# A change to a kernel

A Trainium2 kernel in raw Bass. Each change is traced through the code before it is run; then its result is given, and at the end why.

## The inputs

From the reference program:

~~~python
D_MODEL = 1024
BATCH = 1
SEQ = 256
DEPTH = 2
HEAD_DIM = 64
ROPE_THETA = 10000.0
EPS = 1e-6
Q_BLOCK = 128
A_HEADS = 4
MOBA_BLOCK = 256
MOBA_TOPK = 3
B_HEADS = 8
B_KV_HEADS = 2
WINDOW = 128
C_HEADS = 4
C_HALF = HEAD_DIM // 2
N_BRANCH = 3
D_FF = 2816
CONV_W = 3
A_W = A_HEADS * HEAD_DIM
B_QW = B_HEADS * HEAD_DIM
B_KVW = B_KV_HEADS * HEAD_DIM
C_W = C_HEADS * HEAD_DIM
IN_SIZES = (A_W, A_W, A_W, B_QW, B_KVW, B_KVW, C_W, C_W, C_W, N_BRANCH * D_MODEL)
IN_COLS = sum(IN_SIZES)
SPLIT_POINTS = tuple(np.cumsum(IN_SIZES)[:-1].tolist())
RWKV_HEADS = 8
RWKV_HEAD_DIM = 64
RWKV_WIDTH = RWKV_HEADS * RWKV_HEAD_DIM
DECAY_LORA = 64
AAA_LORA = 64
GATE_LORA = 128
RWKV_GN_EPS = 64e-5
RWKV_COLS = 3 * RWKV_WIDTH + DECAY_LORA + AAA_LORA + GATE_LORA
CONF_WIDTH = 256
CONF_CONV_WIDTH = 31
CONF_COLS = 2 * CONF_WIDTH
SHORT_WIDTH = 256
SHORT_CONV_WIDTH = 3
SHORT_COLS = 3 * SHORT_WIDTH
N_BRANCHES = 3
GATE_COLS = N_BRANCHES * D_MODEL
N_EXPERTS = 8
TOP_K = 2
def setup_inputs(seed=0):
    out = dict(first_inputs(seed))
    for name, value in second_inputs(seed + 1).items():
        if name != "x":
            out[name + "_2"] = value
    return out
def setup_inputs(seed=0):
    import zlib
    import numpy as np
    out = dict(_drawn_inputs(seed))
    spreads = {}
    factors = {'qn_a': 7.883,
     'kn_a': 8.0,
     'qn_b': 8.0,
     'kn_b': 8.0,
     'sinks': 7.046,
     'qn_c': 3.396,
     'kn_c': 3.256,
     'subln': 3.274,
     'conv_b': 4.725,
     'rwkv_w2_2': 8.0,
     'rwkv_a0_2': 5.546,
     'rwkv_k_k_2': 43.535,
     'rwkv_k_a_2': 7.489,
     'rwkv_ln_g_2': 30.483,
     'rwkv_ln_b_2': 29.517,
     'conf_dw_b_2': 5.206,
     'conf_ln_g_2': 21.696,
     'conf_ln_b_2': 23.408}
    for name, (base, spread) in spreads.items():
        noise = np.random.default_rng([zlib.crc32(name.encode()), seed]).standard_normal(out[name].shape)
        drawn = base * np.exp(spread * noise) if base else spread * noise
        out[name] = __import__('jax').numpy.asarray(drawn.astype(out[name].dtype))
    for name, factor in factors.items():
        out[name] = (out[name] * factor).astype(out[name].dtype)
    return out
~~~

## The kernel

This version passes the check below. Parts that the changes do not touch are left out, as marked.

~~~python
from contextlib import ExitStack
import numpy as np
import concourse.bass as bass
from concourse import mybir
F32 = mybir.dt.float32
F32R = mybir.dt.float32r
ALU = mybir.AluOpType
ACT = mybir.ActivationFunctionType
AX = mybir.AxisListType
P = 128
SEQ = 256
TB = SEQ // P
D = 1024
KT = D // P
DEPTH = 2
FF = 2816
FJ = FF // 256
# ... lines 18 to 20 left out
HD = 64
N_QK = 13
CHUNK = 64
KAPPA = float(np.exp(-0.5))
# ... lines 25 to 31 left out
N_PROJ = 4
N_OUT = 4
LAYER1 = N_IN1 + N_PROJ + N_OUT + 3 * FJ
# ... lines 35 to 37 left out
MIX2_0 = DEPTH * LAYER1
FFN_0 = MIX2_0 + MIX2
# ... lines 40 to 74 left out
def homes():
    aside = {}
    for l in range(DEPTH):
        for n in range(2):
            aside[l * LAYER1 + N_IN1 + n] = RING + n
            aside[(MIX2_0, MIX2_1)[l] + N_IN2 + N_PROJ + n] = RING + n
    out = []
    for u in range(MOE_0):
        out.append(aside.get(u, sum(v not in aside for v in range(u)) % RING))
# ... lines 84 to 94 left out
def param_names():
    n = Names()
    for l in range(DEPTH):
        for name, w in (("attn_norm", 8), ("mlp_norm", 8), ("q_gain", N_QK), ("subln", 1), ("sinks", 8), ("lam", 128),
                        ("conv_w", 3 * 44), ("conv_b", 44)):
            n.add(f"{name}{l}", w)
        for name, w in (("mu", 14), ("w0", 4), ("a0", 4), ("k_k", 4), ("k_a", 4), ("r_k", 4), ("conf_dw", 62),
                        ("conf_b", 2), ("conf_g", 2), ("conf_lb", 2), ("short_dw", 6), ("lora", 512), ("g2", 512)):
            n.add(f"{name}{l}", w)
    n.add("router", KT * N_EXP)
# ... lines 105 to 111 stand in the diff
    return n
PAR = param_names()
CST = const_names()
class Steps:
    def __init__(self, sem, known, where):
        self.sem, self.known, self.where = sem, known, where
        self.now, self.steps, self.kind, self.start = 0, {}, "once", 0
    def done(self, *key):
        key = self._named(key)
        self.now += 1
        self.steps[key] = (self.kind, self.now - self.start)
        return self.sem, 1
    def _value(self, kind, n, lag=0):
        if kind == "once":
            return n
        base, per = self.known.get("base", 1), self.known.get("per", 1)
        if kind == "turn":
            return self.where["turn"] * per + (base - lag * per + n)
        return self.where["turns"] * per + (base + n)
    def _named(self, key):
        return (*key, "last turn") if self.where.get("last") else key
    def of(self, *key):
        last = self._named(key)
        key = last if last in self.steps or last in self.known else key
        return self.sem, self._value(*(self.steps.get(key) or self.known.get(key, ("once", 1))))
# ... lines 137 to 143 left out
        self.kind, self.start = "turn", self.now
        self.steps["base"] = self.now
    def again(self):
        self.steps["per"] = self.now - self.start
        self.now = self.start
    def leave(self):
        self.kind, self.start = "after", self.now
        self.where["turn"], self.where["last"] = self.where["turns"], True
def emit(nc, known, stream, par_d, cst_d, rows_d, x_d, out_d, n_stages):
    turn_rows_d = nc.dram_tensor("turn_rows", (SEQ, D), F32).ap()
    ctx = ExitStack()
    with ctx:
        def sb(name, width):
            return ctx.enter_context(nc.sbuf_tensor(name, [P, -(-width // 8) * 8], F32))[:, 0:width]
        where = {"turn": None, "turns": None, "last": False}
        def steps(name):
            return Steps(ctx.enter_context(nc.semaphore(name)), known.get(name, {}), where)
# ... lines 161 to 175 left out
        Z = sb("Z", 21504)
# ... lines 177 to 200 left out
        banks = [ctx.enter_context(nc.psum_tensor(f"bank{i}", [P, 512], F32))[:, :] for i in range(8)]
# ... lines 202 to 204 left out
        def ct(name, i=0, n=None):
            a, w = CST.at[name]
            return cst[:, a + i:a + (w if n is None else i + n)]
        small_at = {}
        def sm(name, width):
            if name not in small_at:
                used = sum(w for _, w in small_at.values())
                assert used + width <= 512
# ... lines 213 to 218 stand in the diff
        G = steps("pool_done")
        s_head = ctx.enter_context(nc.semaphore("head_loaded"))
        s_const = ctx.enter_context(nc.semaphore("const_loaded"))
        s_par = ctx.enter_context(nc.semaphore("par_loaded"))
        s_x = [ctx.enter_context(nc.semaphore(f"x{tb}_loaded")) for tb in range(TB)]
        s_norm_rows = ctx.enter_context(nc.semaphore("norm_rows_loaded"))
        s_group_rows = ctx.enter_context(nc.semaphore("group_rows_loaded"))
        s_out = ctx.enter_context(nc.semaphore("out_stored"))
        s_rows_kept = ctx.enter_context(nc.semaphore("rows_kept"))
        s_rows_asked = ctx.enter_context(nc.semaphore("rows_asked"))
        s_gathered = ctx.enter_context(nc.semaphore("rows_gathered"))
        s_slot = [ctx.enter_context(nc.semaphore(f"slot{i}_loaded")) for i in range(RING + 2)]
        s_moe_slot = [ctx.enter_context(nc.semaphore(f"moe_slot{i}_loaded")) for i in range(MOE_RING)]
        block = ctx.enter_context(nc.Block())
# ... lines 233 to 256 left out
        def cols3(i):
            return slice(i * P, (i + 1) * P)
        QK_TILES = {0: 0, 1: 1, 2: 2, 3: 3, 6: 4, 7: 5, 8: 6, 9: 7, 10: 8, 12: 9, 13: 10, 14: 11, 15: 12}
        QK_PAIRS = [(0, 2), (2, 2), (4, 2), (6, 2), (8, 1), (9, 2), (11, 2)]
# ... lines 261 to 266 left out
        for h in range(4):
            for c in range(2):
                JOBS.append((f"c{c}", h, 6 + h // 2, 64 * (h % 2), 9 + h // 2, 11 + h // 2, 64 * (h % 2) + 32 * c, 32,
                             384 + h * 64))
        PAIRS = [(JOBS[2 * t], JOBS[2 * t + 1]) for t in range(len(JOBS) // 2)]
        N_PAIRS = len(PAIRS)
        PAIR_UNIT = [0, 1, 3, 4, 5, 6, 7]
# ... lines 274 to 279 stand in the diff
            return 4 * c if c < 9 else 36 + 8 * (c - 9)
        def norm_cols(i):
            c, m = QK_PAIRS[i]
            return slice(norm_at(c), norm_at(c) + m * TB * tile_heads(c))
        def attention_schedule():
            out, step_at = [], [2 * k for k in STEP_IN]
            def step(half):
                if half not in step_at:
                    return
                t = step_at.index(half)
# ... lines 290 to 299 left out
            for k in range(N_IN1):
                if k - 3 in PAIR_UNIT and QK_PAIRS[PAIR_UNIT.index(k - 3)][0] in KEY_TILES:
                    out.append(("spread", PAIR_UNIT.index(k - 3)))
                out.append(("half", 2 * k))
                if k - 2 in PAIR_UNIT:
                    out.append(("rotate", PAIR_UNIT.index(k - 2)))
                    out.append(("sumsq", PAIR_UNIT.index(k - 2)))
# ... lines 307 to 341 left out
        qk = Z[:, 0:N_QK * SEQ]
# ... lines 343 to 346 left out
        rot = Z[:, o + 2048:o + 3072].rearrange("p (b n) -> p b n", b=2)
# ... lines 348 to 350 left out
        cs = rot[:, 0, :]
# ... lines 352 to 380 left out
        row_at = ctx.enter_context(nc.sbuf_tensor("row_at", [P, 8], mybir.dt.uint32))[:, 0:1]
        turn_cells = ctx.enter_context(nc.sbuf_tensor("turn_cells", [1, 2 + MORE], mybir.dt.int32))[:, :]
# ... lines 383 to 397 left out
        BR, BA, KR, KA = (slice(64 * i, 64 * i + 64) for i in range(4))
# ... lines 399 to 414 left out
        def halves(v):
            return v.rearrange("p (b n) -> p b n", n=SEQ)
        def grow(v, shape, axis):
            return v.unsqueeze(axis).broadcast_to(shape)
        def load_turns(eng):
            eng.wait_ge(*V.of("turns"))
            where["turns"] = eng.value_load(turn_cells[0:1, 0:1], min_val=N_EXP - 1, max_val=N_EXP - 1 + MORE)
        @block.sync
        def _(sp):
            x_rows, out_rows = (d.rearrange("(b p) n -> p b n", p=P) for d in (x_d, out_d))
            sp.dma_start(xr[:, 0, :], x_rows[:, 0, :]).then_inc(s_x[0], 16)
            sizes = [(par, par_d, PAR.at["attn_norm0"][1], PAR.at["mu0"][0], s_par),
                     (cst, cst_d, CST.at["ident"][1], CST.at["chunk"][0], s_const)]
            for to, src, w, _, _ in sizes:
                sp.dma_start(to[:, 0:w], src[:, 0:w]).then_inc(s_head, 16)
# ... lines 430 to 435 stand in the diff
                    split = any(f <= user < f + FFN for f in ffn_starts)
                    sp.wait_ge(*(V.of("lo", user) if split else T.of("unit", user)))
# ... lines 438 to 443 stand in the diff
                        sp.dma_start(to[:, w:x], src[:, w:x]).then_inc(sem, 16)
                if u == N_IN1:
                    for to, src, w, x, sem in sizes:
                        sp.dma_start(to[:, x:], src[:, x:]).then_inc(sem, 16)
            if n_stages == 4:
                def load(i, expert):
                    sp.dma_start(moe_slot(i), stream[expert * FFN + (MOE_0 + i)]).then_inc(s_moe_slot[MOE_SLOT.at[i]], 16)
# ... lines 451 to 455 left out
                def turn(n, peeled, expert, next_expert):
                    where["turn"] = n
                    for i in range(2, FFN + 2):
                        user = MOE_SLOT.last_user(i)
                        if user >= 2:
                            sp.wait_ge(*V.of("moe_lo", user))
                        elif peeled:
                            sp.wait_ge(*(V.of("first_lo", user) if user >= 0 else first_free(i)))
                        else:
                            sp.wait_ge(*V.before("moe_lo", user % FFN))
# ... lines 466 to 469 left out
                def further(n):
                    return sp.value_load(turn_cells[0:1, bass.ds(n - (N_EXP - 1), 1)], min_val=0, max_val=N_EXP - 1)
                for i in range(2):
                    sp.wait_ge(*first_free(i))
                    load(i, 0)
                turn(0, True, 0, 1)
                with sp.Fori(1, N_EXP - 1) as n:
                    turn(n, False, n, n + 1)
                load_turns(sp)
                turn(N_EXP - 1, False, N_EXP - 1, sp.value_load(turn_cells[0:1, 1:2], min_val=0, max_val=N_EXP - 1))
                with sp.If(N_EXP - 1 < where["turns"]):
                    with sp.Fori(N_EXP, where["turns"] + 1) as n:
                        turn(n, False, further(n), further(n + 1))
                where["last"] = True
            for tb in range(TB):
                sp.wait_ge(*(V.of("x2", 1, tb) if n_stages == 4 else V.of("final")))
                sp.dma_start(out_rows[:, tb, :], xr[:, tb, :]).then_inc(s_out, 16)
            if n_stages >= 3:
                sp.wait_ge(*G.of("final"))
            sp.wait_ge(s_out, 32)
        @block.tensor
        def _(pe):
            where["last"] = False
            mm = nc.tensor.matmul
            def turn_block(src, tag, l, tb, ready, free=None):
                pe.wait_ge(*ready)
                for k in range(KT):
# ... lines 497 to 499 left out
                    t = nc.tensor.transpose(turn_bank(k)[:, at:at + P], src[:, tb, k * P:(k + 1) * P], ct("ident"))
# ... lines 501 to 519 left out
            def turn_first(tag, l):
                pe.wait_ge(*A.of("first_tokens", tag, l))
                for c in range(2):
                    for tb in range(TB):
                        r = nc.tensor.transpose(banks[2][:, c * SEQ + tb * P:c * SEQ + (tb + 1) * P],
                                                first_tokens[:, tb * SEQ + c * P:tb * SEQ + (c + 1) * P], ct("ident"))
# ... lines 526 to 532 left out
            def features_split(bank, w, x, halves=(0, 1)):
                for c in halves:
                    for k in range(KT):
                        at = slice(k * 256 + c * P, k * 256 + (c + 1) * P)
# ... lines 537 to 568 left out
            def project(l, blk, splits, u0, last_ready, bank_free=None, last_turned=None):
# ... lines 570 to 573 left out
                for n, (c, b) in enumerate(BRANCHES[blk]):
# ... lines 575 to 577 left out
                    elif bank_free:
# ... lines 579 to 596 left out
            def project_out(l, blk, u0):
# ... lines 598 to 600 left out
                for n, c, tb, half in steps:
# ... lines 602 to 612 left out
                    elif (n, c) == (3, 1):
                        r.then_inc(*T.done("rows", blk, l, tb, half))
                T.same(("rows", blk, l, 1, 1), ("unit", u))
            def block1(l):
                u0 = l * LAYER1
# ... lines 618 to 636 left out
                for kind, n in SCHED:
                    if kind == "half":
                        half(n // 2, n % 2)
                    elif kind == "sumsq":
                        c, m = QK_PAIRS[n]
                        if l == 0 and n == 0:
                            pe.wait_ge(s_const, 16)
                        pe.wait_ge(*A.of("square", l, c + m - 1))
                        if n >= 1:
                            pe.wait_ge(*A.of("qrms", l, n - 1))
                        for j in range(c, c + m):
                            for tb in range(TB):
                                at = norm_at(j) + tb * tile_heads(j)
                                r = mm(banks[6][:, at:at + tile_heads(j)], squares[:, j * SEQ + tb * P:j * SEQ + (tb + 1) * P],
                                       ct("ones64")[:, 0:P:HD] if c < 9 else ct("ones32")[:, 0:P:32], start=True, stop=True)
                        r.then_inc(*T.done("sumsq", l, n))
# ... lines 653 to 666 stand in the diff
                            r = nc.tensor.transpose(banks[3][:, tb * P:(tb + 1) * P], vb_rows[:, tb * P:(tb + 1) * P], ct("ident"))
                        r.then_inc(*T.done("vb", l))
                    elif kind == "score":
                        pe.wait_ge(*G.of("roped", l, PAIR_OF[PAIRS[n][0][4]]))
                        pe.wait_ge(*V.of("key_normed", l, PAIR_OF[PAIRS[n][0][5]]))
                        if n:
                            pe.wait_ge(*V.of("masked", l, n - 1 if n < 3 else n - 2))
                        if n >= 3 and br_pairs(n - 3):
                            pe.wait_ge(*A.of("probT", l, n - 3))
                        if n == 3:
                            pe.wait_ge(*A.of("qrms", l, len(QK_PAIRS) - 1))
                            pe.wait_ge(*V.of("key_normed", l, len(QK_PAIRS) - 1))
                        for late in range(2):
                            for bank, (br, h, ot, ob, qt, kt, base, kk_, vc) in zip(score_banks(n), PAIRS[n]):
                                q = qk[base:base + kk_, qt * SEQ:(qt + 1) * SEQ]
                                k = qk[base:base + kk_, kt * SEQ:(kt + 1) * SEQ]
# ... lines 683 to 686 left out
                    elif kind == "turn":
# ... lines 688 to 690 left out
                        for j in ((0, 1) if br_pairs(n) else (1,)):
                            for i in range(3):
                                at = 3 * j + i if br_pairs(n) else i
                                r = nc.tensor.transpose(banks[2][:, at * P:(at + 1) * P] if at < 4 else turned_late(n, at - 4),
                                                        prob[:, (n + 1) % 3, j, cols3(i)], ct("ident"))
                        r.then_inc(*T.done("turnp", l, n))
                    elif kind == "value" and values_in(n):
# ... lines 698 to 709 left out
                for i in range(2):
# ... lines 711 to 713 left out
                    r = mm(banks[0][:, i * SEQ:(i + 1) * SEQ], ct("ones64"), cs[:, i * SEQ:(i + 1) * SEQ],
# ... lines 715 to 723 left out
                for (kind, j), n in FFN_UNIT.items():
# ... lines 725 to 732 left out
                        if j >= 2:
                            pe.wait_ge(*V.of("conv", kind, l, j - 2))
                        r = features_split(banks[4 + 2 * (j % 2) + (kind == "up")], *ffn_parts(n))
                    r.then_inc(*T.done("unit", u))
                    T.same((kind, l, j), ("unit", u))
                    if n == 1:
# ... lines 739 to 751 stand in the diff
                    u = FFN_0 + n
                    if n == 0:
                        continue
                    pe.wait_ge(*V.of("lo", u))
                    if kind == "down":
                        pe.wait_ge(*V.of("dense_hidden", j))
# ... lines 758 to 768 left out
            def rwkv(l, fill, conformer):
                tc = nc.tensor
                def heads_and_chunks(hs):
                    return [(h, slice(64 * c, 64 * c + 64)) for h in hs for c in range(2)]
# ... lines 773 to 783 left out
                for i in range(2):
                    mm(banks[i], ct("ones64"), flat(t3)[:, i * 512:(i + 1) * 512], start=True, stop=True)\
# ... lines 786 to 788 left out
                for x, src, ready in ((2, v_, V.of("shift", l, 5)), (0, b_, V.of("bn", l)), (1, k_, V.of("kt", l))):
                    pe.wait_ge(*ready)
                    for tb in range(TB):
                        if n >= 2:
                            pe.wait_ge(*A.of("tm", l, n - 2))
                        elif n == 0:
                            pe.wait_ge(*V.of("kkms", l))
                        for t in range(4):
                            r = tc.transpose(banks[2 + n % 2][:, t * P:(t + 1) * P], src[:, t, tb * P:(tb + 1) * P],
                                             ct("ident"))
# ... lines 799 to 802 left out
                for tb in range(TB):
                    for t in range(4):
                        r = mm(banks[0][:, tb * 8 + 2 * t:tb * 8 + 2 * t + 2], t0[:, t, tb * P:(tb + 1) * P],
                               ct("heads2"), start=True, stop=True)
# ... lines 807 to 811 left out
                for p in range(TB):
# ... lines 813 to 816 left out
                    def quarters():
                        for c in range(2):
                            for odd in range(2):
                                yield c, odd, slice(64 * c, 64 * c + 64), slice(64 * odd, 64 * odd + 64)
# ... lines 821 to 838 left out
                    for lv in range(5):
                        inner, outer = level_fill(p, lv)
                        for g in range(2):
                            hs = range(4 * g, 4 * g + 4)
                            if lv == 0:
                                pe.wait_ge(*G.of("tri1", l, p, g))
# ... lines 845 to 847 left out
                            pe.wait_ge(*G.of("off", l, p, lv, g))
# ... lines 849 to 853 left out
                        for g in range(2):
                            hs = range(4 * g, 4 * g + 4)
                            pe.wait_ge(*(V.of("inv", l, p, lv - 1, g) if lv else G.of("first", l, p, g)))
# ... lines 857 to 983 left out
            if n_stages == 4:
# ... lines 985 to 990 left out
                mm(three[:, 2, :], ct("ones"), sel[:, 1, 0:8], start=False, stop=True).then_inc(*T.done("places"))
# ... lines 992 to 1004 left out
                def turn(n, peeled, last=False):
# ... lines 1006 to 1019 left out
                    def turn_hidden(j):
# ... lines 1021 to 1023 left out
                        for c in range(2):
                            r = nc.tensor.transpose(banks[6][:, c * P:(c + 1) * P], hid_m[:, j % 2, c * P:(c + 1) * P],
                                                    ct("ident"))
                            if c == 0 and peeled and j in SCATTER:
                                r.then_inc(*T.done("scattered", SCATTER.index(j)))
# ... lines 1029 to 1068 left out
                                r = nc.tensor.transpose(banks[7][:, tb * P:(tb + 1) * P], pickw[:, tb, :], ct("ident"))
# ... lines 1070 to 1099 left out
        def _(sc):
# ... lines 1101 to 1157 left out
            def block1(l):
# ... lines 1159 to 1188 left out
                def unit(n):
# ... lines 1190 to 1198 left out
                    elif n == 5:
                        act_(qk[:, 8 * SEQ:9 * SEQ], bank[:, 0:SEQ], ACT.Copy, scale=pr(f"q_gain{l}", 8)).then_inc(*A.done("q8", l))
                        act_(squares[:, 8 * SEQ:9 * SEQ], bank[:, 0:SEQ], ACT.Square).then_inc(*A.done("square", l, 8))
                        act_(vb_rows, bank[:, SEQ:2 * SEQ], ACT.Copy).then_inc(*A.done("in1", l, n))
                    elif n < 9:
                        c = QK_TILES[2 * n]
                        act_(squares[:, c * SEQ:(c + 2) * SEQ], bank, ACT.Square).then_inc(*A.done("square", l, c + 1))
# ... lines 1206 to 1211 left out
                for kind, n in SCHED:
# ... lines 1213 to 1219 left out
                    if kind == "sumsq":
                        c, m = QK_PAIRS[n]
                        sc.wait_ge(*T.of("sumsq", l, n))
                        dim = HD if c < 9 else 32
# ... lines 1224 to 1252 left out
                    elif kind == "turn":
# ... lines 1254 to 1256 left out
                        to = probTs[turned_to(n)]
                        if br_pairs(n):
                            act_(to[:, 0:512], banks[2], ACT.Copy).then_inc(*A.done("probT", l, n))
# ... lines 1260 to 1262 left out
                        else:
                            act_(to[:, (n % 2) * 384:(n % 2 + 1) * 384], banks[2][:, 0:384], ACT.Copy).then_inc(*A.done("probT", l, n))
# ... lines 1265 to 1329 left out
            def mixer(l, u0):
# ... lines 1331 to 1393 left out
                sc.wait_ge(*G.of("cumex", l))
# ... lines 1395 to 1463 left out
            if n_stages == 4:
# ... lines 1465 to 1477 left out
                def turn(n, peeled, last=False):
# ... lines 1479 to 1487 left out
                    for half in range(2):
                        if peeled:
                            act_(y_hi[:, half:half + 1], ct("ones", 0, 1), ACT.Copy).then_inc(*A.done("y", half))
# ... lines 1491 to 1539 left out
        def _(ve):
# ... lines 1541 to 1610 left out
            def rms_apply(tag, l, tb):
                ve.wait_ge(*G.of("rstd", tag, l, tb))
# ... lines 1613 to 1661 left out
            def block1(l):
                u0 = l * LAYER1
# ... lines 1664 to 1675 left out
                def quarter(n, q, hi, ready):
                    at = slice(q * 512, (q + 1) * 512)
# ... lines 1678 to 1698 left out
                lam_init = 0.8 - 0.6 * float(np.exp(-0.3 * l))
# ... lines 1700 to 1716 left out
                def qk_norm(i):
                    ve.wait_ge(*A.of("qrms", l, i))
                    v.reciprocal(norms[:, norm_cols(i)], norms[:, norm_cols(i)]).then_inc(*V.done("qrstd", l, i))
                    c, m = QK_PAIRS[i]
                    if c in KEY_TILES:
# ... lines 1722 to 1724 left out
                                      grow(norms[:, norm_cols(i)], [P, n, m * SEQ // n], 2)).then_inc(*V.done("wide_norms", l, i))
                def key_norm(i):
                    c, m = QK_PAIRS[i]
                    k = qk[:, c * SEQ:(c + m) * SEQ]
                    ve.wait_ge(*T.of("spread", l, i))
                    ve.wait_ge(*G.of("roped", l, i))
                    v.tensor_tensor(k, k, banks[7][:, 0:m * SEQ], ALU.mult).then_inc(*V.done("key_normed", l, i))
# ... lines 1732 to 1741 stand in the diff
                    if kind == "half" and n % 2 == 0 and n:
                        split(n // 2 + 1)
                    if kind == "sumsq":
                        qk_norm(n)
                    if kind == "spread":
                        key_norm(n)
                    if kind == "vb":
                        lambda_sums()
                    if kind == "rotate":
# ... lines 1751 to 1758 left out
                    blocks = (slice(0, 128), slice(128, 384))
                    if kind == "score":
                        mask = ct("window" if br == "b" else "causal")
# ... lines 1762 to 1781 left out
                    elif kind == "norm":
# ... lines 1783 to 1826 left out
                def second_split(i):
                    if i:
                        for q in ((0, 1) if i == 4 else (i + 1,) if i < 3 else ()):
                            at = slice(q * 512, (q + 1) * 512)
# ... lines 1831 to 1863 left out
            def layer_norm(tag, l, out_key, ready, add, lo=None):
# ... lines 1865 to 1883 left out
                def scale(tb):
                    ve.wait_ge(*G.of("lnrstd", tag, l, tb))
# ... lines 1886 to 1918 left out
            def mixer(l, u0):
# ... lines 1920 to 1986 left out
                ve.wait_ge(*G.of("cumex", l))
# ... lines 1988 to 2043 left out
                def group_norm_end(tb):
                    o, og = rwo[:, tb, :], heads_of(rwo, tb)
                    ve.wait_ge(*G.of("grstd", l, tb))
# ... lines 2047 to 2075 left out
                for p in range(TB):
                    for pair in range(2):
                        for odd in range(2):
# ... lines 2079 to 2082 left out
                            v.tensor_tensor(gram[:, at:at + 2, :].rearrange("p h (w n) -> p (h w) n", w=2),
                                            banks[2 * pair + odd].rearrange("p (q n) -> p q n", q=4),
                                            grow(ct("chunk"), [P, 4, P], 1), ALU.mult).then_inc(*V.done("gram", l, p, pair, odd))
                    for g in range(2):
# ... lines 2087 to 2089 left out
                        v.tensor_tensor(tri[:, 4 * g:4 * g + 4, :], banks[g][:, 0:256].rearrange("p (h n) -> p h n", h=4),
                                        grow(ct("first"), [P, 4, 64], 1), ALU.mult).then_inc(*V.done("first", l, p, g))
# ... lines 2092 to 2171 left out
            if n_stages == 4:
# ... lines 2173 to 2246 left out
                v.tensor_tensor(which, mine, grow(ct("slots", 0, 8), [P, MORE, 8], 1), ALU.mult).then_inc(*V.done("which"))
# ... lines 2248 to 2261 left out
                def y_low(half, key):
                    at = slice(half * 512, (half + 1) * 512)
                    v.scalar_tensor_tensor(out=y_lo[:, at], in0=banks[half], scalar=sm("slot_weight", 1),
                                           in1=y_hi[:, at].bitcast(F32), op0=ALU.mult, op1=ALU.subtract).then_inc(*key)
                def turn(n, peeled, last=False):
                    where["turn"] = n
# ... lines 2268 to 2280 left out
                    for i in range(2, FFN + 2):
                        at = i % FFN
                        if i == 4:
                            for half in range(2):
                                ve.wait_ge(*A.of("y", half))
                                if peeled:
                                    v.tensor_copy(y_lo[:, half:half + 1], ct("ones", 0, 1)).then_inc(*V.done("y", half))
# ... lines 2288 to 2294 left out
                        if kind == "far":
# ... lines 2296 to 2298 left out
                            elif not peeled:
# ... lines 2300 to 2302 left out
                        if kind == "far" and j:
                            hT(j - 1)
                            if j - 1 in SCATTER:
                                accumulate(SCATTER.index(j - 1))
# ... lines 2307 to 2328 left out
                with ve.Fori(1, where["turns"]) as n:
                    turn(n, False)
                V.leave()
                turn(where["turns"], False, True)
# ... lines 2333 to 2346 left out
        def _(po):
            where["last"] = False
            g = nc.gpsimd
            def own():
                po.wait_ge(*G.last())
# ... lines 2352 to 2354 left out
            def rms(tag, l):
                for tb in range(TB):
                    po.wait_ge(*V.of("rms", tag, l, tb))
                    power(sm("rstd", 2)[:, tb:tb + 1], sm("ms", 2)[:, tb:tb + 1], G.done("rstd", tag, l, tb))
            def block1(l):
                rms("b1", l)
                def roped(i):
# ... lines 2362 to 2368 stand in the diff
                    g.tensor_tensor(q, q, rot[:, i % 2, 0:w], ALU.add).then_inc(*G.done("roped", l, i))
                for i in range(len(QK_PAIRS)):
                    roped(i)
                if l == 0:
                    load_norm_rows(0, 0)
                    load_group_rows(0)
                rms("f1", l)
            def ln(tag, l, key):
                for tb in range(TB):
                    po.wait_ge(*V.of("lnvar", tag, l, tb))
                    power(sm("rstd", 2)[:, tb:tb + 1], sm("ms", 2)[:, tb:tb + 1], G.done("lnrstd", tag, l, tb))
                po.wait_ge(*V.of(key, l, TB - 1))
# ... lines 2381 to 2386 left out
            def mixer(l, u0):
                def group_rstd(tb):
                    po.wait_ge(*V.of("gms", l, tb))
                    var = sm("gvar", 16)[:, 8 * tb:8 * tb + 8]
                    power(var, var, G.done("grstd", l, tb))
                def masked(p, lv, gg):
                    hs = slice(4 * gg, 4 * gg + 4)
                    g.tensor_tensor(off[:, hs, :], gram[:, hs, BA], grow(ct("levels", lv * 64, 64), [P, 4, 64], 1), ALU.mult)\
                        .then_inc(*G.done("off", l, p, lv, gg))
                if l == 0:
                    po.wait_ge(s_par, 32)
                    po.wait_ge(s_const, 32)
                po.wait_ge(*V.of("cum", l))
                g.tensor_tensor(flat(t2), flat(t1), flat(t0), ALU.subtract).then_inc(*G.done("cumex", l))
                for p in range(TB):
                    for gg in range(2):
                        hs = slice(4 * gg, 4 * gg + 4)
                        po.wait_ge(*V.of("first", l, p, gg))
                        po.wait_ge(*V.of("gram", l, p, 1, gg))
                        if p:
                            po.wait_ge(*T.of("o", l, 1))
                        else:
                            po.wait_ge(*V.of("bonus", l))
                            po.wait_ge(*V.of("ends", l))
                        ident4 = grow(ct("unit"), [P, 4, 64], 1)
                        g.tensor_tensor(tri[:, hs, :], tri[:, hs, :], ident4, ALU.add).then_inc(*G.done("tri1", l, p, gg))
                        masked(p, 0, gg)
                        inv = invs[0]
                        g.tensor_tensor(inv[:, hs, :], gram[:, hs, BA], grow(ct("near"), [P, 4, 64], 1), ALU.mult)\
                            .then_inc(*G.done("inv1", l, p, gg))
                        own()
                        g.tensor_tensor(inv[:, hs, :], inv[:, hs, :], ident4, ALU.add).then_inc(*G.done("first", l, p, gg))
                    for lv in range(5):
                        for gg in range(2):
                            if lv:
                                po.wait_ge(*T.of("lev", l, p, lv - 1, gg))
# ... lines 2423 to 2428 left out
            g.memset(mh, -0.5).then_inc(*G.done("minus_half"))
# ... lines 2430 to 2432 left out
            if n_stages >= 3:
                mixer(0, MIX2_0)
                po.wait_ge(*V.of("gb", 0))
                load_group_rows(1)
                ln("ln2", 0, "x2")
            if n_stages == 4:
# ... lines 2439 to 2442 left out
                po.wait_ge(s_rows_kept, 16 * TB)
                def turn(n):
                    where["turn"] = n
                    po.wait_ge(*V.of("row_at"))
# ... lines 2447 to 2450 left out
                load_turns(po)
                with po.Fori(1, where["turns"]) as n:
                    turn(n)
                where["turn"], where["last"] = where["turns"], True
                ln("ln2", 1, "x2")
            G.steps[("final",)] = (G.kind, G.now - G.start)
    return {"matmul_done": T.steps, "scalar_done": A.steps, "vector_done": V.steps, "pool_done": G.steps}
def constants():
    f = np.float32
    c = {}
    i, j = np.meshgrid(np.arange(P), np.arange(P), indexing="ij")
    c["ident"] = (i == j).astype(f)
    c["ones64"] = (i // 64 == j // 64).astype(f)
    c["ones32"] = (i // 32 == j // 32).astype(f)
# ... lines 2465 to 2481 stand in the diff
    same = i // CHUNK == j // CHUNK
    strict, upto = (same & (i < j)).astype(f), (same & (i <= j)).astype(f)
    c["chunk"] = np.concatenate([upto[:, 0:64] + upto[:, 64:128], strict[:, 0:64] + strict[:, 64:128]], 1)
    c["earlier"] = (i < j).astype(f)
    c["slots"] = j.astype(f)
    c["ones"] = np.ones((P, P), f)
    def level(n, lo, hi):
        return ((lo // (2 * n) == hi // (2 * n)) & (lo % (2 * n) < n) & (hi % (2 * n) >= n)).astype(f)
# ... lines 2490 to 2492 left out
    c["levels"] = np.concatenate([narrow(level(n, i, j)) for n in (2, 4, 8, 16, 32)], 1)
    c["unit"] = narrow((i == j).astype(f))
    c["heads2"] = (i[:, 0:2] // 64 == j[:, 0:2]).astype(f)
    c["reset"] = np.tile((np.arange(SEQ) % CHUNK != 0).astype(f), (P, 1))
    e, g = np.meshgrid(np.arange(8), np.arange(8), indexing="ij")
    c["token"] = (i + P * j)[:, 0:TB].astype(f)
    c["tie"] = np.tile((g < e).astype(f).reshape(1, 64), (P, 1))
    return pack(CST, c)
def pack(names, arrays):
    out = np.zeros((P, names.size), np.float32)
# ... lines 2503 to 2509 left out
def paired_units(gate, up):
    pair = np.concatenate([u.reshape(KT, P, -1, 256).transpose(2, 1, 0, 3) for u in (gate, up)], 3)
# ... lines 2512 to 2515 left out
def lay_out(x):
    stream, par = np.empty((N_UNITS, P, UNIT), np.float32), {}
# ... lines 2518 to 2523 left out
        for kind, j in ffn_order():
# ... lines 2525 to 2527 left out
        for kind, j in moe_order():
            put(down[j:j + 1] if kind == "down" else pair[j, int(kind == "far")][None])
    for l in range(DEPTH):
        w = np.array(x["w_in"][l])
# ... lines 2532 to 2540 left out
        two = lambda n: np.tile(x[n][l], 2).reshape(P, 1)
        four = lambda n: np.tile(x[n][l], 4).reshape(P, 1)
        par[f"q_gain{l}"] = np.concatenate([two("qn_a")] * 2 + [two("kn_a")] * 2 + [two("qn_b")] * 4 + [two("kn_b")]
                                           + [four("qn_c")] * 2 + [four("kn_c")] * 2, 1)
        par[f"subln{l}"] = two("subln")
        par[f"sinks{l}"] = np.tile(x["sinks"][l].reshape(1, 8), (P, 1))
        lam = np.concatenate([x[n][l] for n in ("lam_q1", "lam_k1", "lam_q2", "lam_k2")])
        par[f"lam{l}"] = np.tile(lam.reshape(1, 128), (P, 1))
        par[f"conv_w{l}"] = x["conv_w"][l].reshape(3, 44, P).transpose(2, 0, 1).reshape(P, 132)
        par[f"conv_b{l}"] = columns(x["conv_b"][l])
    for l in range(DEPTH):
# ... lines 2552 to 2565 left out
        par[f"lora{l}"] = np.concatenate([x["rwkv_w2_2"][l], x["rwkv_a2_2"][l]], 0)
# ... lines 2567 to 2569 left out
    rows = np.stack([np.concatenate([x[n][l] for n in ("ln1_g_2", "ln1_b_2", "ln2_g_2", "ln2_b_2", "rwkv_ln_g_2",
# ... lines 2571 to 2573 left out
def kernel(**inputs):
    import concourse.bacc as _bacc
    from concourse.bass_utils import run_bass_kernel_spmd as _run
    arrays = lay_out({n: np.asarray(a) for n, a in inputs.items()})
# ... lines 2578 to 2587 left out
~~~

## The check

Each version is built for the chip and then run in the instruction-level simulator with its race detector on. The run must end, and the outputs must be finite and agree with the reference within bounds. A version can fail by a data race, a semaphore race, a deadlock, NaN or inf, wrong values, a read of memory that it has not written, or a refusal by the build. The simulator fills memory that was never written with NaN and refuses most reads of bytes that still belong to an earlier tile.

## Change 1, to the kernel above

~~~diff
--- before.py
+++ after.py
@@ -105,7 +105,7 @@
     return n
 def const_names():
     n = Names()
-    for name, w in (("ident", 128), ("ones64", 128), ("ones32", 128), ("rot64", 128), ("rot32", 128), ("mean256", 128),
+    for name, w in (("ident", 128), ("ones64", 128), ("ones32", 128), ("mean256", 128),
                     ("causal", 384), ("window", 384), ("cos64", 256), ("sin64", 256), ("cos32", 256), ("sin32", 256),
                     ("chunk", 128), ("earlier", 128), ("slots", 128), ("ones", 128), ("first", 64), ("near", 64), ("levels", 5 * 64), ("unit", 64), ("heads2", 2), ("reset", 256), ("tie", 64), ("token", TB)):
         n.add(name, w)
@@ -213,6 +213,7 @@
                 small_at[name] = (used, width)
             a, w = small_at[name]
             return small[:, a:a + w]
+        s_halves = ctx.enter_context(nc.semaphore("halves_swapped"))
         T = steps("matmul_done")
         A = steps("scalar_done")
         V = steps("vector_done")
@@ -274,6 +275,15 @@
         PAIR_OF = {c + j: i for i, (c, m) in enumerate(QK_PAIRS) for j in range(m)}
         VB_AT, STEP_IN = 7, (6, 8, 9, 10, 11, 12, 13, 14, 15, 16, 17, 18, 19)
         KEY_TILES = (2, 3, 8, 11, 12)
+        SWAP_AFTER = 5
+        def half_rows(i):
+            half = 32 if QK_PAIRS[i][0] < 9 else 16
+            return [(slice(a, a + half), slice(a ^ half, (a ^ half) + half)) for a in range(0, P, half)]
+        def halves_swapped(l, i):
+            per = [len(half_rows(n)) for n in range(len(QK_PAIRS))]
+            return s_halves, 16 * (l * sum(per) + sum(per[:i + 1]))
+        def pair_copied(l, i):
+            return A.of("square", l, 8) if QK_PAIRS[i][0] == 8 else A.of("in1", l, PAIR_UNIT[i])
         def tile_heads(c):
             return 2 if c < 9 else 4
         def norm_at(c):
@@ -430,6 +440,13 @@
             sp.dma_start(xr[:, 1, :], x_rows[:, 1, :]).then_inc(s_x[1], 16)
             n_main = {1: LAYER1, 2: 2 * LAYER1, 3: FFN_0 + FFN, 4: MOE_0}[n_stages]
             ffn_starts = [l * LAYER1 + N_IN1 + N_PROJ + N_OUT for l in range(DEPTH)] + [FFN_0]
+            def swap_halves(l, i):
+                c, m = QK_PAIRS[i]
+                sp.wait_ge(*pair_copied(l, i))
+                if i >= 2:
+                    sp.wait_ge(*G.of("roped", l, i - 2))
+                for to, of in half_rows(i):
+                    sp.dma_start(rot[to, i % 2, 0:m * SEQ], qk[of, c * SEQ:(c + m) * SEQ]).then_inc(s_halves, 16)
             for u in range(n_main):
                 if HOME[u] in HOME[:u]:
                     user = max(w for w in range(u) if HOME[w] == HOME[u])
@@ -438,6 +455,8 @@
                 if HOME[u] >= RING:
                     l = u // LAYER1 if u < MIX2_0 else int(u >= MIX2_1)
                     sp.wait_ge(*(T.of("sumsq", l, len(QK_PAIRS) - 1) if u < MIX2_0 else T.of("o", l, 3)))
+                if u < MIX2_0 and u % LAYER1 - SWAP_AFTER in PAIR_UNIT:
+                    swap_halves(u // LAYER1, PAIR_UNIT.index(u % LAYER1 - SWAP_AFTER))
                 sp.dma_start(slot(u), stream[u]).then_inc(s_slot[HOME[u]], 16)
                 if u == 2:
                     for to, src, w, x, sem in sizes:
@@ -653,14 +672,13 @@
                     elif kind == "spread":
                         c, m = QK_PAIRS[n]
                         pe.wait_ge(*V.of("wide_norms", l, n))
-                        pe.wait_ge(*V.of("rotsin", l, n))
+                        if n > 1:
+                            pe.wait_ge(*V.of("key_normed", l, 1 if n == 4 else 4))
                         for j in range(m):
                             for tb in range(TB):
                                 at = slice(j * SEQ + tb * P, j * SEQ + (tb + 1) * P)
                                 r = nc.tensor.transpose(banks[7][:, at], wide_norms[:, at], ct("ident"))
                         r.then_inc(*T.done("spread", l, n))
-                    elif kind == "rotate":
-                        rotate(l, n)
                     elif kind == "vb":
                         pe.wait_ge(*A.of("in1", l, 5))
                         for tb in range(TB):
@@ -739,13 +757,6 @@
                         turn_first("f1", l)
                         T.same(("gate", l, 0), ("first", "f1", l))
                 T.same(("rows", "f1", l, 1, 1), ("unit", u))
-            def rotate(l, i):
-                c, m = QK_PAIRS[i]
-                pe.wait_ge(*A.of("square", l, c + m - 1) if c == 8 else A.of("in1", l, PAIR_UNIT[i]))
-                if i >= 1:
-                    pe.wait_ge(*V.of("key_normed" if QK_PAIRS[i - 1][0] in KEY_TILES else "rotsin", l, i - 1))
-                mm(banks[7][:, 0:m * SEQ], ct("rot64" if c < 9 else "rot32"), qk[:, c * SEQ:(c + m) * SEQ],
-                   start=True, stop=True).then_inc(*T.done("rotated", l, i))
             def swiglu():
                 first_unit(xr, "f2", 0, [V.of("x1", 0, tb) for tb in range(TB)], V.of("lnres", "ln1", 0, 1), FFN_0, *ffn_parts(0), KT)
                 for (kind, j), n in FFN_UNIT.items():
@@ -1732,10 +1743,8 @@
                 def qk_rot(i):
                     c, m = QK_PAIRS[i]
                     w, dim = m * SEQ, "64" if c < 9 else "32"
-                    ve.wait_ge(*T.of("rotated", l, i))
-                    if i >= 2:
-                        ve.wait_ge(*G.of("roped", l, i - 2))
-                    v.tensor_tensor(halves(rot[:, i % 2, 0:w]), halves(banks[7][:, 0:w]),
+                    ve.wait_ge(*halves_swapped(l, i))
+                    v.tensor_tensor(halves(rot[:, i % 2, 0:w]), halves(rot[:, i % 2, 0:w]),
                                     grow(ct("sin" + dim), [P, m, SEQ], 1), ALU.mult)\
                         .then_inc(*V.done("rotsin", l, i))
                 for kind, n in SCHED:
@@ -2362,7 +2371,7 @@
                     c, m = QK_PAIRS[i]
                     w, dim = m * SEQ, "64" if c < 9 else "32"
                     q = qk[:, c * SEQ:(c + m) * SEQ]
-                    po.wait_ge(*T.of("rotated", l, i))
+                    po.wait_ge(*halves_swapped(l, i))
                     g.tensor_tensor(halves(q), halves(q), grow(ct("cos" + dim), [P, m, SEQ], 1), ALU.mult).then_inc(*G.done("cosq", l, i))
                     own()
                     po.wait_ge(*V.of("rotsin", l, i))
@@ -2465,17 +2474,11 @@
     c["mean256"] = np.full((P, P), 1.0 / 256, f)
     for dim in (64, 32):
         half = dim // 2
-        rot = np.zeros((P, P), f)
-        for m in range(P):
-            if m % dim < half:
-                rot[m + half, m] = -1.0
-            else:
-                rot[m - half, m] = 1.0
-        c[f"rot{dim}"] = rot
+        sign = np.where(np.arange(P) % dim < half, -1.0, 1.0).astype(f)[:, None]
         inv = (f(1.0) / np.power(f(10000.0), np.arange(0, dim, 2, dtype=f) / f(dim))).astype(f)
         ang = np.arange(SEQ, dtype=f)[None, :] * inv[np.arange(P) % half][:, None]
         c[f"cos{dim}"] = np.cos(ang).astype(f)
-        c[f"sin{dim}"] = np.sin(ang).astype(f)
+        c[f"sin{dim}"] = sign * np.sin(ang).astype(f)
     causal = np.where(j <= i, 0.0, -BIG).astype(f)
     c["causal"] = np.concatenate([causal, np.zeros((P, P), f), causal], 1)
     c["window"] = np.concatenate([causal, np.where(j > i, 0.0, -BIG).astype(f), causal], 1)
~~~

### Trace

1. The diff in order.
   - Constants: `rot64` and `rot32` leave `const_names`.
   - Semaphore: `halves_swapped` (`s_halves`) is new.
   - Helpers: `SWAP_AFTER`, `half_rows`, `halves_swapped` and `pair_copied` are new.
   - Sync queue: `swap_halves` copies `qk` to `rot[:, i % 2]` with partition halves exchanged, called from the load loop.
   - TensorE: `rotate` goes; `spread` waits `key_normed` of the previous key pair instead of `rotsin`.
   - VectorE: `qk_rot` waits `s_halves` and works in place on `rot`, no longer reading bank 7.
   - GpSimd: `roped` waits `s_halves` instead of `rotated`.
   - Host: the sign moves into `sin64`/`sin32`.

2. Values. `half_rows(0)` has half = 32: (0:32 from 32:64), (32:64 from 0:32), (64:96 from 96:128), (96:128 from 64:96). For pairs 5 and 6 half = 16, giving eight pieces such as 0:16 from 16:32. The old matrix gave -x[m+half] in a head's lower half and x[m-half] in the upper. The new `sign` is -1 for `p % dim < half` and 1 elsewhere, multiplied into the sine by destination partition. The products agree. The shown uses of the removed constants were only in `rotate`.

3. Operand legality. The copies are F32 to F32, SBUF to SBUF, on the sync queue, with partitions in dim 0 of both sides. No cast or accumulation is involved. `qk_rot` reads and writes the same elements with the same pattern on partitions 0 to 127, so the in-place form has no shifted overlap. Legal.

4. Is `qk` complete before the copy, and unmodified during it? `pair_copied` waits for `in1` of unit 0, 1, 3, 4, 6 or 7, or for `square` of tile 8, which ScalarE signals after `q8`. These are the same keys that the removed `rotate` waited for. The later overwrite by GpSimd (`cosq`) comes after `halves_swapped(l, i)`. That order is only as good as that wait; step 7 takes it up.

5. Is `rot[:, i % 2]` free when the copy lands? For i = 2 the sync queue waits `roped(l, 0)`; for i = 6, `roped(l, 4)`. `roped` itself follows `rotsin`, so both readers are through. For layer 1, i = 0 and 1, the wait on `in1` of layer 1 follows the whole of layer 0 through TensorE, including the score reads and the use of `cs`. Closed as far as printed.

6. Can the sync queue block itself? The calls come at u % LAYER1 = 5, 6, 8, 9, 10, 11, 12, for units 0, 1, 3, 4, 5, 6, 7. IN_COLS = 5376 and 5376/256 = 21, so the aside slots, at `N_IN1` and `N_IN1 + 1`, read as u = 21 and 22, beyond 12; their `sumsq` wait does not precede a swap. At u = 5 the wait is for unit 0, with units 0 to 4 already queued. VectorE takes `rotate` 0 at k = 2, after `split(3)`, and unit 3 is queued by then. For pair 6, u = 12 needs unit 7 and `roped(4)`; units up to 11 are queued. No cycle shows; RING is in left-out lines.

7. Which increments can meet the wait of pair i? `per` is [4, 4, 4, 4, 4, 8, 8], sum 36. In layer 0 the thresholds are 64, 128, 192, 256, 320, 448, 576; layer 1 begins at 576 and ends at 1152. Every copy of every pair does `.then_inc(s_halves, 16)` on one semaphore. Pair 0's wait is `s_halves >= 64`, held by both VectorE and GpSimd. Pair 1's four copies are issued at u = 6 after `wait_ge(*pair_copied(l, 1))` only, since `if i >= 2` skips the `roped` wait. Does anything make pair 1's copies start after pair 0's have finished, or after the waiters passed 64? The sync queue waits on ScalarE's `in1` of unit 1, which does not depend on the swap, and any slot wait at u = 6 concerns an earlier unit. Nothing printed waits for `s_halves` on the sync queue at all.

8. Does the queue's order close that? The Trainium skill's page on DMA says that completion is not FIFO per issuing engine, and that where two DMAs in flight share one semaphore the earlier one's threshold can be filled by the later one's early engine completions; it asks for one semaphore per in-flight slot. A 32-partition copy spreads over up to 16 engines that finish independently. Example: pair 0 has posted 60 of its 64, pair 1's engines post 4, the semaphore reads 64, and pair 0's last pieces are still moving. `qk_rot(0)` would then read `rot[:, 0]` before it is written, and `cosq` would overwrite `qk` under the copy's read.

9. Does the overlap recur with the `roped` wait? For i = 3 the queue waits `roped(l, 1)`, which ensures only that the wait at 128 passed. Pair 2's threshold is 192 and its copies can still be in flight while pair 3's are issued. For i = 6, `roped(l, 4)` leaves pair 5 open in the same way. So the waits for pairs 0 and 2 to 5 can each be met by the next pair's increments; pair 6 of layer 0 is followed only by layer 1, which depends on its result.

10. Remaining places. The `spread` transposes write bank 7 for pairs 1, 4, 6; the new waits `key_normed(1)` and `key_normed(4)` cover VectorE's last bank-7 read, and pair 1 of layer 1 follows the layer-0 scores that waited `key_normed` of pair 6. Removing `rotate` also removes the wait on `rotated` ahead of the reads of `cos64`/`sin64`, whose load is counted on `s_const`. Printed TensorE code waits `s_const` only at `sumsq` 0, after `rotate` 0 in the schedule; the line that covered that read is left out, so this stays open.

11. Weighing. Layout, sign, buffer reuse and queue order hold. The shared cumulative semaphore does not: unordered increments of pair i + 1 can satisfy the wait of pair i, by construction from the first two swaps. The consequent stale read is possible only on some timings, while the ambiguous wait is present on every schedule. The forecast is a semaphore race reported on `halves_swapped`.

Verdict before the run: it fails with a semaphore race (chance of passing: 12 in 100).

### Result

The version failed with a semaphore race.

~~~text
SemaphoreRace: DVE (I-17060) waits for semaphore $100 halves_swapped >= 64, which can be met by SP (I-93) (incremented it to 16), SP (I-94) (incremented it to 32), SP (I-95) (incremented it to 48), SP (I-96) (incremented it to 64) and also by SP (I-94) (incremented it to 32), SP (I-95) (incremented it to 48), SP (I-96) (incremented it to 64), SP (I-100) (incremented it to 80): on hardware the wait may pass after either.
~~~

## Trying a fix

Step 7 found it. On `halves_swapped`, DVE I-17060 waits for 64; SP I-93 to I-96 are pair 0's four copies, and I-100 is pair 1's, whose 16 can replace I-93's. The open order of `s_const` in step 10 gets a wait of its own too.

~~~diff
--- before.py
+++ after.py
@@ -214,5 +214,5 @@
             a, w = small_at[name]
             return small[:, a:a + w]
-        s_halves = ctx.enter_context(nc.semaphore("halves_swapped"))
+        s_halves = [ctx.enter_context(nc.semaphore(f"halves_swapped{b}")) for b in range(2)]
         T = steps("matmul_done")
         A = steps("scalar_done")
@@ -282,5 +282,5 @@
         def halves_swapped(l, i):
             per = [len(half_rows(n)) for n in range(len(QK_PAIRS))]
-            return s_halves, 16 * (l * sum(per) + sum(per[:i + 1]))
+            return s_halves[i % 2], 16 * (l * sum(per[i % 2::2]) + sum(per[i % 2:i + 1:2]))
         def pair_copied(l, i):
             return A.of("square", l, 8) if QK_PAIRS[i][0] == 8 else A.of("in1", l, PAIR_UNIT[i])
@@ -444,8 +444,10 @@
                 c, m = QK_PAIRS[i]
                 sp.wait_ge(*pair_copied(l, i))
+                if l == 0 and i == 0:
+                    sp.wait_ge(s_const, 16)
                 if i >= 2:
                     sp.wait_ge(*G.of("roped", l, i - 2))
                 for to, of in half_rows(i):
-                    sp.dma_start(rot[to, i % 2, 0:m * SEQ], qk[of, c * SEQ:(c + m) * SEQ]).then_inc(s_halves, 16)
+                    sp.dma_start(rot[to, i % 2, 0:m * SEQ], qk[of, c * SEQ:(c + m) * SEQ]).then_inc(s_halves[i % 2], 16)
             for u in range(n_main):
                 if HOME[u] in HOME[:u]:
~~~

Each buffer of `rot` now has its own count, 320 and 256 per layer. Pair i + 2 increments only after `roped(l, i)`, which follows both waits; layer 1 follows through `in1`. The `s_const` load is issued at u = 2, before its new wait at u = 5, so that wait cannot block, and its second load comes later on the same queue. One more semaphore is needed. Left-out uses of `Z` or bank 7 could still hide a data race. Chance of passing: 80 in 100.

The patched version passed the check.

The run confirms that one count per `rot` buffer ends the semaphore race; the patched version was not run on a chip. The patch cures the fault and keeps neighbouring pairs' copies overlapping. The `s_const` wait was not tested alone. It rests on an order that left-out lines may already give, so it may be more than needed, and it can hold unit 5's load behind the constants. The printed lines show no other place to mend.

## Why change 1 failed

With DMA increments like these, a wait for a count is safe from an uncounted increment only when that increment is ordered after the wait or after the increments counted. The DMA skill page gives the reason: completion is not FIFO per issuing engine, so each in-flight slot needs its own semaphore. Before the change `rotate` signalled through TensorE's own count, in program order. By that page a chip could let `qk_rot` read stale `rot` rows, and `cosq` overwrite `qk` under the copy (not run).

The trace in hindsight. The forecast was right, and step 7 decided it; step 8 gave the rule. Step 7's thresholds hold on recount, from 64 to 576 in layer 0 and 1152 at the end of layer 1. Step 6 takes the aside units as 21 and 22 by inference, since `N_IN1` is left out. Step 10 left the `s_const` order ahead of `cos64` and `sin64` open. The patched version adds a wait for it, so its pass does not tell whether the left-out lines already gave that order.

To carry over. When DMAs for successive buffers count up one semaphore, check that the next group's increments are ordered after each wait on the earlier group, or after the increments that this wait counts; a wait that guards only reuse two groups later leaves neighbouring groups in flight together.
